# A change to a kernel

A Trainium2 kernel in Tile. Each change is traced through the code before it is run; then its result is given, and at the end why.

## The inputs

From the reference program:

~~~python
D_MODEL = 1024
BATCH = 1
SEQ = 512
DEPTH = 1
N_MEM = 256
A_HEADS = 4
A_HEAD_DIM = 64
A_V_DIM = 2 * A_HEAD_DIM
B_GROUPS = ((128, 1), (512, 4), (2048, 16))
B_HEADS_PER_GROUP = 4
B_HEAD_DIM = 128
C_HEADS = 4
C_HEAD_DIM = 128
N_BRANCHES = 3
BRANCH_WIDTH = 512
D_FF = -(-8 * D_MODEL // (3 * 256)) * 256
Q_BLOCK = 128
EPS = 1e-6
ALIBI_MAX_BIAS = 8.0
A_QK_COLS = A_HEADS * 2 * A_HEAD_DIM
A_V_COLS = A_HEADS * A_V_DIM
B_COLS = len(B_GROUPS) * B_HEADS_PER_GROUP * B_HEAD_DIM
C_Q_COLS = C_HEADS * C_HEAD_DIM
IN_SIZES = (A_QK_COLS, A_QK_COLS, A_V_COLS, B_COLS, B_COLS, B_COLS, C_Q_COLS)
D_IN = sum(IN_SIZES)
DEPTH_2 = 2
CHUNK = 64
D_MIX = D_MODEL
D_A = D_MIX // 2
D_B = D_MIX - D_A
HGRN_KDIM = 128
HGRN_HEADS = D_A // HGRN_KDIM
HGRN_VDIM = D_A // HGRN_HEADS
POOL_WINDOWS = (2, 4, 8, 16)
POOL_GROUPS = len(POOL_WINDOWS)
POOL_CH = D_B // POOL_GROUPS
D_IN_2 = 4 * D_A + D_B
D_FF_2 = ((8 * D_MODEL // 3) + 127) // 128 * 128
XA_HEADS = 4
def setup_inputs(seed=0):
    out = dict(first_inputs(seed))
    for name, value in second_inputs(seed + 1).items():
        if name != "x":
            out[name + "_2"] = value
    return out
def setup_inputs(seed=0):
    import zlib
    import numpy as np
    out = dict(_drawn_inputs(seed))
    spreads = {}
    factors = {'b_gate': 8.0,
     'a_q_norm': 4.396,
     'a_k_norm': 4.758,
     'a_lambda_k1': 8.0,
     'a_lambda_q2': 8.0,
     'a_subln': 4.902,
     'b_q_norm': 8.0,
     'b_k_norm': 8.0,
     'mem_norm': 8.0,
     'c_q_norm': 8.0,
     'c_k_norm': 8.0,
     'norm_ffn': 2.847,
     'xa_norm_2': 5.387,
     'mem_norm_2': 3.686,
     'ffn2_norm_2': 4.833}
    for name, (base, spread) in spreads.items():
        noise = np.random.default_rng([zlib.crc32(name.encode()), seed]).standard_normal(out[name].shape)
        drawn = base * np.exp(spread * noise) if base else spread * noise
        out[name] = __import__('jax').numpy.asarray(drawn.astype(out[name].dtype))
    for name, factor in factors.items():
        out[name] = (out[name] * factor).astype(out[name].dtype)
    return out
~~~

## The kernel

This version passes the check below. Parts that the changes do not touch are left out, as marked.

~~~python
from contextlib import ExitStack
import numpy as np
import concourse.bass as bass
import concourse.tile as tile
from concourse import mybir
F32 = mybir.dt.float32
F32R = mybir.dt.float32r
U32 = mybir.dt.uint32
I32 = mybir.dt.int32
U8 = mybir.dt.uint8
AF = mybir.ActivationFunctionType
ALU = mybir.AluOpType
AX = mybir.AxisListType
T, D, F, M = 512, 1024, 2816, 256
FT = F // 128
EPS = 1e-6
NEG = -1.0e30
FGROUPS = ((0, 8), (8, 8), (16, 6))
POOLW = (2, 4, 8, 16)
COLS = [
    ("norm_mix", 8), ("mem_norm", 8), ("norm_ffn", 8), ("b_gate", 24),
    ("a_q_norm", 1), ("a_k_norm", 1), ("a_subln", 1), ("b_q_norm", 1), ("b_k_norm", 1),
# ... lines 23 to 27 left out
COL = {}
NCOL = 0
# ... lines 30 to 32 left out
def wstat(w):
    k, m = w.shape
    return np.ascontiguousarray(
        w.reshape(k // 128, 128, m // 128, 128).transpose(2, 1, 0, 3)
    ).reshape(m // 128, 128, k)
def wmov(w):
    k, m = w.shape
    return np.ascontiguousarray(w.reshape(k // 128, 128, m).transpose(1, 0, 2)).reshape(128, -1)
# ... lines 41 to 85 left out
def constants():
# ... lines 87 to 111 left out
    return {
        "bias_a": ba, "bias_b": bb, "masks": mk.reshape(128, 448), "cinv": ci,
        "ident": np.eye(128, dtype=np.float32),
    }
class Job:
    def __init__(self, gen):
        self.gen, self.done, self.res = gen, False, None
    def step(self):
        try:
            return next(self.gen)
        except StopIteration as e:
            self.done, self.res = True, e.value
            return 0.0
class Jobs:
    def __init__(self):
        self.queue, self.late = [], []
    def add(self, gen):
        j = Job(gen)
        self.queue.append(j)
        return j
    def defer(self, after, gen):
        j = Job(gen)
        self.late.append([after, j])
        return j
    def step(self):
        if self.late and (self.late[0][0] <= 0 or not self.queue):
            j = self.late.pop(0)[1]
            while not j.done:
                j.step()
            return 0.0
        if not self.queue:
            return None
        j = self.queue[0]
        t = j.step()
        if j.done:
            self.queue.pop(0)
        for l in self.late:
            l[0] -= t
        return t
    def pump(self, us):
        while us > 0:
            t = self.step()
            if t is None:
                return
            us -= t
    def need(self, *jobs):
        for j in jobs:
            while not j.done:
                self.step()
    def weave(self, gen, scale=1.0):
        while True:
            try:
                gap = next(gen)
            except StopIteration as e:
                return e.value
            self.pump(gap * scale)
class Builder:
    def __init__(self, ctx, tc, t, out, dbg=None, plan=None):
        self.tc, self.nc, self.t, self.out, self.dbg = tc, tc.nc, t, out, dbg or {}
        p = lambda name, bufs, **k: ctx.enter_context(tc.tile_pool(name=name, bufs=bufs, **k))
        PS = bass.MemoryType.PSUM
        self.const = p("const", 1)
        self.wpool = p("wpool", 3)
        self.s4 = p("s4", S4)
        self.wk = p("wk", 2)
        self.st = p("st", 4)
        self.jobs = Jobs()
        self.plan, self.used, self.fetched = plan, [], []
        self.keep = p("dram", 1, space=bass.MemoryType.DRAM).tile([2, 8, 128, 512], F32, name="keep")
        self.pmm = p("pmm", 4, space=PS)
        self.po = p("po", 1, space=PS)
        self.ps = p("ps", 3, space=PS)
    def pair(self, name):
        return self.s4.tile([128, 2, 512], F32R, tag="s4", name=name)
    def f4(self, name, shape=(128, 1024)):
        return self.s4.tile(list(shape), F32, tag="s4", name=name)
    def r4(self, name, shape=(128, 1024)):
        return self.s4.tile(list(shape), F32R, tag="s4", name=name)
    def zt(self, name):
        return self.wk.tile([128, 1024], F32, tag="z", name=name, bufs=NZ)
    def ptile(self, name, shape):
        return self.wk.tile(list(shape), F32R, tag="pt", name=name, bufs=NPT)
    def f2(self, name, n=512):
        return self.wk.tile([128, 528], F32, tag="f2", name=name, bufs=NF2)[:, :n]
    def stat(self, name, n=16):
        return self.st.tile([128, n], F32, tag="stat", name=name, bufs=16)
    def astat(self, name):
        return self.st.tile([128, 16], F32, tag="astat", name=name, bufs=8)
    def bank(self, name, n=512):
        return self.pmm.tile([128, n], F32, tag="mm", name=name)
    def sbank(self, name, n=512):
        return self.ps.tile([128, n], F32, tag="ps", name=name)
    def col(self, name, i=0):
        c = COL[name] + i
        return self.cols[:, c:c + 1]
    def split(self, hi, lo, src, scale=None):
        nc = self.nc
        if scale is None:
            nc.scalar.copy(hi, src)
            nc.vector.tensor_tensor(lo, src, hi.bitcast(F32), op=ALU.subtract)
        else:
            nc.scalar.activation(hi, src, AF.Copy, scale=scale)
            nc.vector.scalar_tensor_tensor(lo, src, scale, hi.bitcast(F32), op0=ALU.mult, op1=ALU.subtract)
    def mm3(self, out, ah, al, bh, bl, start, stop):
        mm = self.nc.tensor.matmul
        mm(out, ah, bh, start=start, stop=False)
        mm(out, ah, bl, start=False, stop=False)
        mm(out, al, bh, start=False, stop=stop)
    def wload(self, name, *idx, cols=None):
        key = (name, idx, cols)
        self.used.append(key)
        if self.plan is None:
            return self.wfetch(key)
        n = len(self.used)
        assert self.plan[n - 1] == key
        while len(self.fetched) < min(n + AHEAD, len(self.plan)):
            self.fetched.append(self.wfetch(self.plan[len(self.fetched)]))
        return self.fetched[n - 1]
    def wfetch(self, key):
# ... lines 231 to 237 left out
        raw = self.wpool.tile([128, 1024], F32, tag="wraw", name="wraw", bufs=WRAW)
        hi = self.wpool.tile([128, 1024], F32R, tag="whi", name="whi", bufs=WHL)
        lo = self.wpool.tile([128, 1024], F32R, tag="wlo", name="wlo", bufs=WHL)
# ... lines 241 to 243 left out
    def rsqrt(self, y, v, n):
        nc = self.nc
        h = self.stat("rs_h")[:, :n]
        t = self.stat("rs_t")[:, :n]
        nc.vector.tensor_scalar(h, v, -0.5, None, op0=ALU.mult)
        nc.vector.tensor_scalar(y.bitcast(U32), v.bitcast(U32), 1, None, op0=ALU.logical_shift_right)
        nc.vector.tensor_scalar(y.bitcast(I32), y.bitcast(I32), -1, 0x5F3759DF, op0=ALU.mult, op1=ALU.add)
        for _ in range(3):
            nc.vector.tensor_tensor(t, y, y, op=ALU.mult)
            nc.vector.tensor_tensor(t, t, h, op=ALU.mult)
            nc.vector.scalar_tensor_tensor(y, t, 1.5, y, op0=ALU.add, op1=ALU.mult)
    def colsum_rsqrt(self, sq, nt, ones):
        nc = self.nc
        ps = self.sbank("ms")
        for b in range(nt):
            nc.tensor.matmul(ps[:, b:b + 1], sq[:, b * 128:(b + 1) * 128], ones, start=True, stop=True)
        v = self.stat("ms_v")[:, :nt]
        nc.vector.tensor_scalar(v, ps[:, :nt], EPS, None, op0=ALU.add)
        r = self.st.tile([128, 4], F32, tag="rt", name="rt", bufs=6)
        self.rsqrt(r[:, :nt], v, nt)
        return r
    def bcast(self, r, nt):
        nc = self.nc
        ps = self.sbank("bc")
        for b in range(nt):
            nc.tensor.matmul(ps[:, b * 128:(b + 1) * 128], r[:, b:b + 1].to_broadcast([128, 128]), self.ident,
                             start=True, stop=True)
        o = self.wk.tile([128, 512], F32, tag="rb", name="rb", bufs=2)
        nc.scalar.copy(o[:, :nt * 128], ps[:, :nt * 128])
        return o
    def sumsq(self, xs, n, add=None):
        nc = self.nc
        add = add or nc.gpsimd
        acc = self.f2("acc", n)
        for k in range(8):
            if k == 0:
                nc.scalar.activation(acc, xs[k], AF.Square)
            else:
                s = self.f2("sq")[:, :n]
                nc.scalar.activation(s, xs[k], AF.Square)
                add.tensor_tensor(acc, acc, s, op=ALU.add)
        return acc
    def gained(self, xs, norm, off, n=512):
# ... lines 287 to 292 left out
        else:
            for k in range(0, 8, 2):
                h = self.s4.tile([128, 2, 2, n], F32R, tag="s4", name=f"m{k}")
# ... lines 296 to 299 left out
    def prep(self, xs, norm, off=0):
        h = self.gained(xs, norm, off)
        r = self.colsum_rsqrt(self.sumsq(xs, 512), 4, self.onesD)
        return h, r, self.bcast(r, 4)
    def gemm_fm(self, out, w, hs, order=None, base=0, start=True, stop=True):
        order = order or range(len(hs))
        wh, wl = w
        for n, k in enumerate(order):
            s = slice((base + k) * 128, (base + k + 1) * 128)
            self.mm3(out, wh[:, s], wl[:, s], hs[k][0], hs[k][1],
                     start=start and n == 0, stop=stop and n == len(order) - 1)
    def gemm_tm(self, outs, wsrc, n, hs):
        mm = self.nc.tensor.matmul
        step = 2
# ... lines 314 to 324 left out
    def load_x(self):
        xs = self.xtiles("x")
        for k in range(8):
            self.nc.sync.dma_start(out=xs[k], in_=self.t["x"][k])
        return xs
    def xtiles(self, name):
        ts = [self.f4(name, (128, 2, 512)) for _ in range(4)]
        return [ts[k // 2][:, k % 2] for k in range(8)]
    def dump(self, name, aps):
        if name in self.dbg:
            for n, ap in enumerate(aps):
                self.nc.sync.dma_start(out=self.dbg[name][n], in_=ap)
    def setup(self):
        nc, t = self.nc, self.t
        c = self.const
        self.ident = c.tile([128, 128], F32, name="ident")
        self.cols = c.tile([128, NCOL], F32, name="cols")
        nc.scalar.dma_start(out=self.cols, in_=t["cols"])
        nc.scalar.dma_start(out=self.ident, in_=t["ident"])
        self.cinv = c.tile([128, 64], F32, name="cinv")
        self.masks = c.tile([128, 576], U8, name="masks")
        self.ones = c.tile([128, 128], F32, name="ones")
        nc.vector.memset(self.ones, 1.0)
        self.onesD = c.tile([128, 1], F32, name="onesD")
        nc.vector.memset(self.onesD, 1.0 / D)
        self.ones128 = c.tile([128, 1], F32, name="ones128")
        nc.vector.memset(self.ones128, 1.0 / 128)
        self.one = self.ones[:, 0:1]
        d = c.tile([128, 48], F32, name="derived")
        self.gqa, self.gsub, self.gqb, self.gqc, self.nlam = (d[:, n:n + 1] for n in range(5))
# ... lines 355 to 358 left out
        self.bgh = c.tile([128, 24], F32, name="bgh")
        b = COL["b_gate"]
        nc.vector.tensor_scalar(self.bgh, self.cols[:, b:b + 24], 0.5, None, op0=ALU.mult)
        self.hnh = c.tile([128, 8], F32, name="hnh")
# ... lines 363 to 365 left out
    def setup_lam(self):
        nc, d = self.nc, self.d
        l = COL["a_lambda_q1"]
        pr = d[:64, 8:10]
        nc.vector.tensor_tensor(pr[:, 0:1], self.cols[:64, l:l + 1], self.cols[:64, l + 1:l + 2], op=ALU.mult)
        nc.vector.tensor_tensor(pr[:, 1:2], self.cols[:64, l + 2:l + 3], self.cols[:64, l + 3:l + 4], op=ALU.mult)
        ps = self.sbank("lam")
        nc.tensor.matmul(ps[:, :2], self.ones[:64], pr, start=True, stop=True)
        nc.scalar.activation(d[:, 10:12], ps[:, :2], AF.Exp)
        nc.vector.tensor_scalar(self.nlam, d[:, 10:11], d[:, 11:12], 0.2, op0=ALU.subtract, op1=ALU.add)
        nc.vector.tensor_scalar(self.nlam, self.nlam, -1.0, None, op0=ALU.mult)
    def setup_lb(self):
# ... lines 378 to 383 left out
        c = self.const.tile([128, 12, 4], F32, name="lbt")
        l = COL["lb_logits_2"]
        a0, a1 = self.cols[:, l:l + 4], self.cols[:, l + 4:l + 8]
        mx, e0, e1, s, r, lb, om, ln1, ln2, g, df, w = (c[:, n] for n in range(12))
# ... lines 388 to 400 left out
        for src, dst in ((lb, ln1), (om, ln2)):
# ... lines 402 to 406 left out
        self.om, self.lnlb, self.lnom, self.lndf = om, ln1, ln2, df
# ... lines 408 to 428 left out
    def headnorm(self, R, nseg, w):
        nc = self.nc
        sq = self.f4("sqr")
        n = nseg * w
        nc.gpsimd.tensor_tensor(sq[:, :n], R, R, op=ALU.mult)
        v = self.stat("hn_v")[:, :nseg]
        nc.vector.tensor_reduce(v, sq[:, :n].rearrange("p (a b) -> p a b", a=nseg), axis=AX.X, op=ALU.add)
        nc.vector.tensor_scalar(v, v, 1.0 / w, EPS, op0=ALU.mult, op1=ALU.add)
        f = self.stat("hn_f")[:, :nseg]
        self.rsqrt(f, v, nseg)
        r3 = R.rearrange("p (a b) -> p a b", a=nseg)
        nc.vector.tensor_tensor(r3, r3, f[:, :, None].to_broadcast([128, nseg, w]), op=ALU.mult)
    def unit(self, u, h, r, gq, gk, seg):
        nc = self.nc
        b = [self.bank("pu", 384) for _ in range(4)]
        yield from self.gemm_tm(b, ("units", u), 384, h)
        R = self.f4("R", (128, 4, 256))
        v = self.pair("v")
        for tt in range(4):
            ts = slice(tt * 128, tt * 128 + 128)
            nc.scalar.activation(R[:, tt], b[tt][:, :256], AF.Copy, scale=r[:, tt:tt + 1])
            self.split(v[:, 0, ts], v[:, 1, ts], b[tt][:, 256:], r[:, tt:tt + 1])
        self.headnorm(R.rearrange("p a b -> p (a b)"), 1024 // seg, seg)
        def late():
            out = []
            for e, g in ((0, gq), (1, gk)):
                ps = self.sbank("tr")
                for tt in range(4):
                    nc.tensor.transpose(ps[:, tt * 128:(tt + 1) * 128], R[:, tt, e * 128:(e + 1) * 128], self.ident)
                qk = self.pair("qk")
                self.split(qk[:, 0], qk[:, 1], ps, g)
                out.append(qk)
            yield 0.5
            return out
        j = self.jobs.defer(9.0, late())
        return j, v
    def unit_res(self, job):
        self.jobs.need(job)
        late, v = job.res
        self.jobs.need(late)
        return late.res[0], late.res[1], v
    def unit_rms_fm(self, po, dst, gcol, extra=None):
        nc = self.nc
        sq = self.f2("osq")
        nc.scalar.activation(sq, po, AF.Square)
        yield 1.0
        r = self.colsum_rsqrt(sq, 4, self.ones128)
        yield 2.0
        rb = self.bcast(r, 4)
        o = self.f2("on")
        nc.vector.scalar_tensor_tensor(o, po, gcol, rb, op0=ALU.mult, op1=ALU.mult)
        if extra is not None:
            nc.gpsimd.tensor_tensor(o, o, extra, op=ALU.mult)
        self.split(dst[:, 0], dst[:, 1], o)
    def staged(self, n, *stages):
        for t in range(n + len(stages) - 1):
            for i in range(len(stages) - 1, -1, -1):
                if 0 <= t - i < n:
                    yield stages[i](t - i)
    def attn_a(self, hd, u):
        nc = self.nc
        q, k, v = u
        bias = self.f4("bias")
        nc.sync.dma_start(out=bias[:, :896], in_=self.t["bias_a"][hd])
        po = self.po.tile([128, 512], F32, tag="po", name="po")
        zs, pts = {}, {}
        def scores(r):
# ... lines 496 to 498 left out
            for c in range(2):
                cp = slice(c * 64, c * 64 + 64)
                s = self.sbank("s")
                self.mm3(s, q[cp, 0, qs], q[cp, 1, qs], k[cp, 0], k[cp, 1], True, True)
                nc.vector.tensor_tensor_reduce(
                    out=z[:, c * 512:(c + 1) * 512], in0=s, in1=bias[:, (3 - r) * 128:(3 - r) * 128 + 512],
                    scale=1.0, scalar=-3.0e38, op0=ALU.add, op1=ALU.max, accum_out=m[:, c:c + 1])
            nc.vector.tensor_scalar(m[:, 2:4], m[:, 0:2], -1.0, None, op0=ALU.mult)
            for c in range(2):
# ... lines 508 to 514 left out
        def turn(r):
            z = zs.pop(r)
            if r % 2 == 0:
                pts[r // 2] = self.ptile("pt", (128, 2, 4, 256))
            pt, c = pts[r // 2], slice(r % 2 * 128, r % 2 * 128 + 128)
            tr = self.sbank("tr")
            for kt in range(4):
                ks = slice(kt * 128, kt * 128 + 128)
                nc.tensor.transpose(tr[:, ks], z[:, ks], self.ident)
            self.split(pt[:, 0, :, c], pt[:, 1, :, c], tr.rearrange("p (a b) -> p a b", a=4))
            return 1.0
        def pv(r):
            if r % 2 == 0:
                return 0.0
            qs = slice((r - 1) * 128, (r + 1) * 128)
            pt = pts.pop(r // 2)
            for kt in range(4):
                ks = slice(kt * 128, kt * 128 + 128)
                self.mm3(po[:, qs], v[:, 0, ks], v[:, 1, ks], pt[:, 0, kt], pt[:, 1, kt], kt == 0, kt == 3)
            return 1.0
        yield from self.staged(4, scores, turn, pv)
        o = self.pair("oa")
        yield from self.unit_rms_fm(po, o, self.gsub)
        return o[:, 0], o[:, 1]
    def attn_b(self, j, us):
        nc = self.nc
        bias = self.f4("bias")
        nc.sync.dma_start(out=bias[:, :896], in_=self.t["bias_b"][j, :, :896])
        bias2 = self.f2("bias2", 256)
        nc.sync.dma_start(out=bias2, in_=self.t["bias_b"][j, :, 896:])
        po = self.po.tile([128, 512], F32, tag="po", name="po")
        (q1, k1, v1), (q2, k2, v2), (q3, k3, v3) = us
        zs, pts, p2s = {}, {}, {}
        def scores(r):
            qs = slice(r * 128, r * 128 + 128)
            z = zs[r] = self.zt("z")
            m = self.astat("m")
            s1, s2 = self.sbank("s1"), self.sbank("s2", 256)
            self.mm3(s1, q1[:, 0, qs], q1[:, 1, qs], k1[:, 0], k1[:, 1], True, True)
            self.mm3(s2[:, :128], q2[:, 0, qs], q2[:, 1, qs], k2[:, 0, qs], k2[:, 1, qs], True, True)
            self.mm3(s2[:, 128:], q3[:, 0, qs], q3[:, 1, qs], k3[:, 0, qs], k3[:, 1, qs], True, True)
            nc.vector.tensor_tensor_reduce(
                out=z[:, :512], in0=s1, in1=bias[:, (3 - r) * 128:(3 - r) * 128 + 512],
                scale=1.0, scalar=-3.0e38, op0=ALU.add, op1=ALU.max, accum_out=m[:, 0:1])
            nc.vector.tensor_tensor_reduce(
                out=z[:, 512:768], in0=s2, in1=bias2,
                scale=1.0, scalar=-3.0e38, op0=ALU.add, op1=ALU.max, accum_out=m[:, 1:2])
            nc.vector.tensor_scalar(m[:, 2:3], m[:, 0:1], m[:, 1:2], -1.0, op0=ALU.max, op1=ALU.mult)
            nc.scalar.activation(z[:, :768], z[:, :768], AF.Exp, bias=m[:, 2:3], accum_out=m[:, 3:4])
# ... lines 564 to 566 left out
        def turn(r):
            z = zs.pop(r)
            if r % 2 == 0:
                pts[r // 2] = self.ptile("pt", (128, 2, 4, 256))
            pt, c = pts[r // 2], slice(r % 2 * 128, r % 2 * 128 + 128)
            p2 = p2s[r] = self.wk.tile([128, 2, 256], F32R, tag="pt2", name="pt2", bufs=3)
            t1, t2 = self.sbank("t1"), self.sbank("t2", 256)
# ... lines 574 to 579 left out
        def pv(r):
# ... lines 581 to 588 left out
            for rr in (r - 1, r):
                p2 = p2s.pop(rr)
                qs = slice(rr * 128, rr * 128 + 128)
                for e, v in ((0, v2), (1, v3)):
                    c = slice(e * 128, e * 128 + 128)
                    self.mm3(po[:, qs], v[:, 0, qs], v[:, 1, qs], p2[:, 0, c], p2[:, 1, c], False, rr == r and e == 1)
            return 1.0
        yield from self.staged(4, scores, turn, pv)
        o = self.pair("ob")
        self.split(o[:, 0], o[:, 1], po)
        return o[:, 0], o[:, 1]
    def attn_mem(self, score, pvs, sc=None):
        nc = self.nc
        z = self.zt("z")
        m = self.astat("m")
        z3 = z.rearrange("p (a b) -> p a b", a=4)
        for qp in range(2):
            s = self.sbank("s")
            for e in range(2):
                score(s[:, e * 256:(e + 1) * 256], 2 * qp + e)
            q2 = slice(2 * qp, 2 * qp + 2)
            nc.vector.tensor_reduce(m[:, q2], s.rearrange("p (a b) -> p a b", a=2), axis=AX.X, op=ALU.max)
            if sc is None:
                nc.vector.tensor_scalar(m[:, 4 + 2 * qp:6 + 2 * qp], m[:, q2], -1.0, None, op0=ALU.mult)
            else:
                nc.vector.scalar_tensor_tensor(m[:, 4 + 2 * qp:6 + 2 * qp], m[:, q2], -1.0, sc[:, q2],
                                               op0=ALU.mult, op1=ALU.mult)
            for e in range(2):
                qt = 2 * qp + e
                nc.scalar.activation(z[:, qt * 256:(qt + 1) * 256], s[:, e * 256:(e + 1) * 256], AF.Exp,
                                     bias=m[:, 4 + qt:5 + qt], scale=1.0 if sc is None else sc[:, qt:qt + 1],
                                     accum_out=m[:, 8 + qt:9 + qt])
            nc.vector.reciprocal(m[:, 12 + 2 * qp:14 + 2 * qp], m[:, 8 + 2 * qp:10 + 2 * qp])
            for qt in (2 * qp, 2 * qp + 1):
                nc.vector.tensor_scalar(z3[:, qt], z3[:, qt], m[:, 12 + qt:13 + qt], None, op0=ALU.mult)
            yield 1.0
        yield 1.0
        pt = self.ptile("pt", (128, 2, 2, 512))
        for mt in range(2):
            tr = self.sbank("tr")
            for qt in range(4):
                nc.tensor.transpose(tr[:, qt * 128:(qt + 1) * 128], z3[:, qt, mt * 128:(mt + 1) * 128], self.ident)
            self.split(pt[:, 0, mt], pt[:, 1, mt], tr)
            yield 1.0
        outs = []
        for vt in pvs:
            po = self.po.tile([128, 512], F32, tag="po", name="po")
            for mt in range(2):
                self.mm3(po, vt[mt][0], vt[mt][1], pt[:, 0, mt], pt[:, 1, mt], mt == 0, mt == 1)
            o = self.pair("om")
            self.split(o[:, 0], o[:, 1], po)
            outs.append((o[:, 0], o[:, 1]))
            yield 1.0
        return outs
    def load_mem(self, src):
        ms = []
        for k in range(0, 8, 4):
            m = self.f4("mem", (128, 4, 256))
            for e in range(4):
                self.nc.sync.dma_start(out=m[:, e], in_=src[k + e])
                ms.append(m[:, e])
        return ms
    def gate_pre(self, g, d, h, rb, th):
        pg = self.bank("pg")
        wg = self.wload("wgate", g * 8 + d)
        self.gemm_fm(pg, wg, h, order=range(4), stop=False)
        yield 2.6
        self.gemm_fm(pg, wg, h, order=range(4, 8), start=False)
        tg = self.f2("tg")
        self.nc.vector.tensor_tensor(tg, pg, rb, op=ALU.mult)
        self.nc.scalar.activation(th, tg, AF.Tanh, bias=self.bgh[:, g * 8 + d:g * 8 + d + 1], scale=0.5)
        yield 2.6
    def gate(self, g, d, o, h, rb, acc, first, th=None):
        nc = self.nc
        if th is None:
            th = self.f2("th")
            yield from self.gate_pre(g, d, h, rb, th)
        pb = self.bank("pb")
        self.gemm_fm(pb, self.wload("wbranch", g, d), o)
        a = acc[d // 2][:, d % 2]
        if first:
            nc.vector.scalar_tensor_tensor(a, th, 1.0, pb, op0=ALU.add, op1=ALU.mult)
        else:
            tb = self.f2("tb")
            nc.vector.scalar_tensor_tensor(tb, th, 1.0, pb, op0=ALU.add, op1=ALU.mult)
            nc.gpsimd.tensor_tensor(a, a, tb, op=ALU.add)
        yield 2.6
    def block1(self):
        nc, t, J = self.nc, self.t, self.jobs
# ... lines 678 to 684 left out
        K = self.f4("K", (128, 2, 512))
# ... lines 686 to 698 left out
        for hp in range(2):
            ps = self.sbank("tr")
            for e in range(2):
                for mt in range(2):
                    nc.tensor.transpose(ps[:, e * 256 + mt * 128:e * 256 + mt * 128 + 128],
                                        K[:, mt, (2 * hp + e) * 128:(2 * hp + e + 1) * 128], self.ident)
            kp = self.pair("ck")
            self.split(kp[:, 0], kp[:, 1], ps, self.col("c_k_norm"))
            ck.append(kp)
        r = self.colsum_rsqrt(self.sumsq(xs, 512), 4, self.onesD)
        rb = self.bcast(r, 4)
# ... lines 710 to 713 left out
        for e in range(2):
            R = self.f4("Rq", (128, 2, 512))
            for n in range(2):
                tt = 2 * e + n
                nc.scalar.activation(R[:, n], b[tt], AF.Copy, scale=r[:, tt:tt + 1])
            self.headnorm(R.rearrange("p a b -> p (a b)"), 8, 128)
            Rs.append(R)
        gk = self.col("a_k_norm")
        ua = [J.add(self.unit(n, h, r, self.gqa, gk, 64)) for n in range(2)]
        self.setup_lam()
        J.pump(10.0)
        def attn_c(i):
            ps = self.sbank("tr")
            for tt in range(4):
                nc.tensor.transpose(ps[:, tt * 128:(tt + 1) * 128], Rs[tt // 2][:, tt % 2, i * 128:(i + 1) * 128], self.ident)
            cq = self.pair("cq")
            self.split(cq[:, 0], cq[:, 1], ps, self.gqc)
            kp, ko = ck[i // 2], (i % 2) * 256
            yield 1.0
            def score(out, qt):
                qs = slice(qt * 128, qt * 128 + 128)
                self.mm3(out, cq[:, 0, qs], cq[:, 1, qs], kp[:, 0, ko:ko + 256], kp[:, 1, ko:ko + 256], True, True)
            vs = slice(i * 128, i * 128 + 128)
            return (yield from self.attn_mem(score, [[(v[:, 0, vs], v[:, 1, vs]) for v in cv]]))
        oc, oa, ob = [], [], []
        for i in range(4):
            oc += J.weave(attn_c(i), GC)
        acc = [self.f4("acc", (128, 2, 512)) for _ in range(4)]
        gates = lambda g, d, o, first, th=None: J.add(self.gate(g, d, o, h, rb, acc, first, th))
        ubs = {}
        unit_b = lambda n: J.add(self.unit(4 + n, h, r, self.gqb, self.col("b_k_norm"), 128))
        for n in range(4):
            u = self.unit_res(ua[n])
            gates(2, 2 * n, oc, True)
            if n < 2:
                ua.append(J.add(self.unit(n + 2, h, r, self.gqa, gk, 64)))
            else:
                ubs[n - 2] = unit_b(n - 2)
            gates(2, 2 * n + 1, oc, True)
            oa.append(J.weave(self.attn_a(n, u), GA))
        ubs[2] = unit_b(2)
        ths, ga, pre = [], iter(range(8)), iter(range(8))
        def th_next():
            d = next(pre)
            if d % 2 == 0:
                self.tp = self.f4("th", (128, 2, 512))
            ths.append(self.tp[:, d % 2])
            J.add(self.gate_pre(1, d, h, rb, ths[d]))
        for j in range(4):
            for _ in range((3, 2, 3, 0)[j]):
                gates(0, next(ga), oa, False)
            if j == 3:
                th_next()
                th_next()
            us = [self.unit_res(ubs[3 * j + g]) for g in range(3)]
            if j < 3:
                for g in range(3):
                    ubs[3 * j + 3 + g] = unit_b(3 * j + 3 + g)
            else:
                for _ in range(4):
                    th_next()
            ob.append(J.weave(self.attn_b(j, us), GB))
        self.dump("oa", [a[0].bitcast(F32) for a in oa])
        self.dump("ob", [a[0].bitcast(F32) for a in ob])
        self.dump("oc", [a[0].bitcast(F32) for a in oc])
        ah = []
        for d in range(8):
            J.need(gates(1, d, ob, False, ths[d] if d < len(ths) else None))
            p = self.pair("ah")
            self.split(p[:, 0], p[:, 1], acc[d // 2][:, d % 2])
            ah.append((p[:, 0], p[:, 1]))
        xn = self.xtiles("xn")
        for d in range(8):
            xo = self.f2("xo")
            nc.sync.dma_start(out=xo, in_=t["x"][d])
            p = self.bank("po")
            self.gemm_fm(p, self.wload("wout", d), ah)
            v = lambda a: a.rearrange("p (r s) -> p r s", r=4)
# ... lines 792 to 794 left out
    def mix(self, xs, l):
# ... lines 796 to 800 left out
        Q = [self.f4("Q") for _ in range(2)]
        Z = [self.f4("Z") for _ in range(2)]
        P = [None, None]
        for dst, m0 in ((Z, 4), (Q, 0)):
# ... lines 805 to 808 left out
        L = [self.f4("L") for _ in range(2)]
        K = [self.f4("K") for _ in range(2)]
# ... lines 811 to 818 left out
        P = Z
# ... lines 820 to 834 left out
        J = self.jobs
        V, G, ob = [None] * 4, [None] * 2, [None] * 4
        def values():
            b = [self.bank("pi") for _ in range(4)]
            yield from self.gemm_tm(b, ("wmixi", l), 512, h)
            for n in range(4):
                v = V[n] = self.pair("v")
                self.split(v[:, 0], v[:, 1], b[n], r[:, n:n + 1])
        def gate(m):
            if m % 2 == 0:
                G[m // 2] = self.f4("G")
            p = self.bank("pg")
            wg = self.wload("wmix", l, 8 + m)
            self.gemm_fm(p, wg, h, order=range(4), stop=False)
            yield 2.6
            self.gemm_fm(p, wg, h, order=range(4, 8), start=False)
            tg, th = self.f2("tg"), self.f2("th")
            tt(tg, p, rb, op=ALU.mult)
            act(th, tg, AF.Tanh, scale=0.5)
            stt(G[m // 2][:, (m % 2) * 512:(m % 2 + 1) * 512], th, 1.0, tg, op0=ALU.add, op1=ALU.mult)
            yield 2.6
# ... lines 856 to 859 left out
        def pool(j):
# ... lines 861 to 869 left out
            tt(u[:, 16:], p, rb, op=ALU.mult)
            cur, step = u, 1
            for n in range(j + 1):
                nx = pads[1 + n % 2]
                lo = 2 * step - 1
                nc.gpsimd.tensor_tensor(nx[:, lo:], cur[:, lo:], cur[:, lo - step:528 - step], op=ALU.add)
                cur, step = nx, 2 * step
            y = self.f2("y")
            stt(y, cur[:, 16:], 1.0 / win, u[:, 16:], op0=ALU.mult, op1=ALU.subtract)
            tt(cur[:, 16:32], cur[:, 16:32], self.cinv[:, j * 16:(j + 1) * 16], op=ALU.mult)
            tt(y[:, :16], cur[:, 16:32], u[:, 16:32], op=ALU.subtract)
            yp = self.pair("yp")
            self.split(yp[:, 0], yp[:, 1], y)
            yield 2.6
            def late():
                p = self.bank("pp")
                ws = slice(j * 128, j * 128 + 128)
                self.mm3(p, wp[:, 0, ws], wp[:, 1, ws], yp[:, 0], yp[:, 1], True, True)
                o = self.pair("ob")
                self.split(o[:, 0], o[:, 1], p, self.col("pool_scale_2", l * 4 + j))
                ob[j] = (o[:, 0], o[:, 1])
                yield 0.7
            return J.defer(8.0, late())
        jv = J.add(values())
        jg = [J.add(gate(m)) for m in range(4)]
        jp = [J.add(pool(j)) for j in range(3)]
        jm = J.add(self.mem_prep(l))
        jp.append(J.add(pool(3)))
        jkv = J.add(self.mem_kv(l, jm))
        oa = []
        for e in range(2):
            oa += J.weave(self.hgrn(e, Q[e], K[e], P[e], V, G, l, jv, jg), GH)
        J.need(jv, *jg, *jp)
        J.need(*[j.res for j in jp])
        J.need(jkv)
        self.dump(f"oa_{l}", [a[0].bitcast(F32) for a in oa])
        self.dump(f"ob_{l}", [a[0].bitcast(F32) for a in ob])
        return oa + ob, jkv.res
    def mix_out(self, o, l):
        nc = self.nc
        xs = self.xtiles("x")
        for d in range(8):
            xo = self.f2("xo")
            nc.sync.dma_start(out=xo, in_=self.keep[l, d])
            p = self.bank("pd")
            self.gemm_fm(p, self.wload("wout2", l, d), o, order=(4, 5, 6, 7, 0, 1, 2, 3))
            nc.vector.tensor_tensor(xs[d], p, xo, op=ALU.add)
        return xs
    def hgrn(self, e, q, k, P, V, Gs, l, jv, jg):
        nc = self.nc
        act, tt = nc.scalar.activation, nc.vector.tensor_tensor
        S = self.f4("S")
        nc.gpsimd.memset(S, 0.0)
        AT = self.zt("AT").rearrange("p (a b) -> p a b", a=8)
# ... lines 924 to 928 left out
        qh, ql = (self.wk.tile([128, 1024], F32R, tag="z", name=n, bufs=NZ) for n in ("qh", "ql"))
        self.split(qh, ql, q)
        for c in range(2):
            ps = self.sbank("dg")
            for b in range(4):
                s = slice((c * 4 + b) * 128, (c * 4 + b + 1) * 128)
                self.mm3(ps[:, b * 128:(b + 1) * 128], kt[0][0][:, s], kt[0][1][:, s], qh[:, s], ql[:, s], True, True)
            nc.vector.copy_predicated(AT[:, 4 * c:4 * c + 4], self.masks[:, None, 448:].to_broadcast([128, 4, 128]),
                                      ps.rearrange("p (a b) -> p a b", a=4))
        yield 1.0
        def halves(a, hs):
            v = a.rearrange("p (g c) -> p g c", c=2 * hs)
            return v[:, :, :hs], v[:, :, hs:]
        X = []
        for n in range(9):
# ... lines 944 to 965 left out
            if n < 7:
                for b in range(8):
                    s, c = slice(b * 128, b * 128 + 128), slice(b * 64, b * 64 + 64)
                    self.mm3(ps[:, c], kk[0][:, s], kk[1][:, s], qc[:, 0, c], qc[:, 1, c], True, True)
                at = AT.rearrange("p a (g c) -> p a g c", c=2 * hs)[:, :, :, hs:]
                mk = self.masks[:, None, n * 64:(n + 1) * 64].to_broadcast([128, 8, 64])
                nc.vector.copy_predicated(at, mk.rearrange("p a (g c) -> p a g c", c=hs),
                                          ps.rearrange("p (a g c) -> p a g c", a=8, c=hs))
            elif n == 7:
                for b in range(4):
                    s = slice(b * 128, b * 128 + 128)
                    self.mm3(ps[:, s], kc[:, 0, s], kc[:, 1, s], qc[:, 0, s], qc[:, 1, s], True, True)
                x = self.pair("x1")
                self.split(x[:, 0], x[:, 1], ps)
                X.append(x)
            else:
                for c in range(2):
                    if c:
                        ps = self.sbank("lv")
                    for b in range(2):
                        s, ts = slice(c * 256 + b * 128, c * 256 + b * 128 + 128), slice(c * 256, c * 256 + 256)
                        self.mm3(ps[:, b * 256:(b + 1) * 256], kc[:, 0, s], kc[:, 1, s], qc[:, 0, ts], qc[:, 1, ts],
                                 True, True)
                    x = self.pair("x2")
                    self.split(x[:, 0], x[:, 1], ps)
                    X.append(x)
            if n < 8:
                G_ = 1024 // (2 * hs)
                nc.gpsimd.tensor_tensor(Sl, Sl, Pr[:, :, hs - 1:hs].to_broadcast([128, G_, hs]), op=ALU.add)
                tt(Pr, Pr, Pl[:, :, hs - 1:hs].to_broadcast([128, G_, hs]), op=ALU.add)
            yield 1.0
        ah, al = self.r4("ah", (128, 8, 128)), self.r4("al", (128, 8, 128))
        self.split(ah, al, AT)
        self.jobs.need(jv)
        yield 1.0
        outs = []
        for c in range(2):
            po = self.po.tile([128, 512], F32, tag="po", name="po")
            vs = slice((2 * e + c) * 128, (2 * e + c + 1) * 128)
            for b in range(4):
                bs = slice(b * 128, b * 128 + 128)
                x1 = slice((2 * c + b // 2) * 128, (2 * c + b // 2 + 1) * 128)
                src = [(b, ah[:, 4 * c + b], al[:, 4 * c + b])]
                if b % 2:
                    src.append((b - 1, X[0][:, 0, x1], X[0][:, 1, x1]))
                if b >= 2:
                    for n in range(2):
                        x2 = slice(n * 256 + (b - 2) * 128, n * 256 + (b - 1) * 128)
                        src.append((n, X[1 + c][:, 0, x2], X[1 + c][:, 1, x2]))
                for n, (sb, hi, lo) in enumerate(src):
                    self.mm3(po[:, bs], V[sb][:, 0, vs], V[sb][:, 1, vs], hi, lo, n == 0, n == len(src) - 1)
            o = self.pair("oh")
            n = l * 4 + 2 * e + c
            self.jobs.need(jg[2 * e + c])
            yield from self.unit_rms_fm(po, o, self.hnh[:, n:n + 1], Gs[e][:, c * 512:(c + 1) * 512])
            outs.append((o[:, 0], o[:, 1]))
        return outs
    def mem_stats(self):
        nc = self.nc
        mem = self.load_mem(self.t["mem2"])
        r = self.colsum_rsqrt(self.sumsq(mem, M), 2, self.onesD)
        self.rm2 = self.const.tile([128, 2], F32, name="rm2")
        nc.vector.tensor_copy(self.rm2, r[:, :2])
        self.rmb2 = self.const.tile([128, 256], F32, name="rmb2")
        nc.vector.tensor_copy(self.rmb2, self.bcast(r, 2)[:, :256])
    def mem_prep(self, l):
        mem = self.load_mem(self.t["mem2"])
        yield 0.0
        return self.gained(mem, "mem_norm_2", l * 8, M)
    def mem_kv(self, l, jm):
        nc, t = self.nc, self.t
        mg = jm.res
        ks = []
        for m in range(8):
            if m % 2 == 0:
                kp = self.pair("xk")
            p = self.bank("pk", 256)
            wk = self.wload("xwk", l, m)
# ... lines 1044 to 1049 left out
            self.split(kp[:, 0, c], kp[:, 1, c], tk)
            ks.append((kp[:, 0, c], kp[:, 1, c]))
            yield 1.3
        vs = [[None, None], [None, None]]
# ... lines 1054 to 1061 left out
    def xattn(self, xs, kv, l):
# ... lines 1063 to 1066 left out
        sc = self.st.tile([128, 4], F32, tag="sc", name="sc", bufs=2)
        nc.vector.tensor_scalar(sc, r, 1.0 / 16, None, op0=ALU.mult)
        J = self.jobs
        def query(m):
            p = self.bank("pq")
            wq = self.wload("xwq", l, m)
            self.gemm_fm(p, wq, h, order=range(4), stop=False)
            yield 2.6
            self.gemm_fm(p, wq, h, order=range(4, 8), start=False)
            q = self.pair("xq")
            self.split(q[:, 0], q[:, 1], p)
            yield 2.6
            return q
        jq = [J.add(query(m)) for m in range(8)]
        J.pump(15.0)
        os = []
        for i in range(4):
            J.need(*jq[2 * i:2 * i + 2])
            qs = [j.res for j in jq[2 * i:2 * i + 2]]
            def score(out, qt, qs=qs, i=i):
                s = slice(qt * 128, qt * 128 + 128)
                for c in range(2):
                    self.mm3(out, qs[c][:, 0, s], qs[c][:, 1, s], ks[2 * i + c][0], ks[2 * i + c][1], c == 0, c == 1)
            pvs = []
            for c in range(2):
                o = slice((i % 2) * 256 + c * 128, (i % 2) * 256 + c * 128 + 128)
                pvs.append([(vs[mt][i // 2][:, 0, o], vs[mt][i // 2][:, 1, o]) for mt in range(2)])
            os += J.weave(self.attn_mem(score, pvs, sc), GX)
        for d in range(8):
            p = self.bank("pd")
            self.gemm_fm(p, self.wload("xwo", l, d), os)
            nc.vector.tensor_tensor(xs[d], p, xs[d], op=ALU.add)
    def final(self, xs):
        nc = self.nc
        r = self.colsum_rsqrt(self.sumsq(xs, 512), 4, self.onesD)
        rb = self.bcast(r, 4)
        for k in range(8):
            y = self.f2("y")
            nc.vector.scalar_tensor_tensor(y, xs[k], self.col("final_norm_2", k), rb, op0=ALU.mult, op1=ALU.mult)
            nc.sync.dma_start(out=self.out[k], in_=y)
# ... lines 1107 to 1127 left out
            self.xattn(xs, kv, l)
            self.dump(f"xa_{l}", xs)
            self.ffn(xs, 2 + 2 * l, "ffn2_norm_2", l * 8, 0.5)
            self.dump(f"f2_{l}", xs)
        self.final(xs)
S4 = 28
NZ = 3
NPT = 2
NF2 = 7
WRAW = 3
WHL = 3
AHEAD = 3
TL = True
GA, GB, GC, GH, GX = 2.2, 2.5, 0.9, 3.2, 1.5
class Planned(Exception):
    pass
def build(nc, arrays, phases="all", dbg=()):
    import concourse.bacc as bacc
    def trace(nc, plan):
        t = {}
        for n, a in arrays.items():
            t[n] = nc.dram_tensor(f"in_{n}_dram", a.shape, mybir.dt.from_np(a.dtype), kind="ExternalInput").ap()
        out = nc.dram_tensor("out_0_dram", (8, 128, T), F32, kind="ExternalOutput").ap()
        dt = {n: nc.dram_tensor(f"dbg_{n}", (k, 128, T), F32, kind="ExternalOutput").ap() for n, k in dbg}
        with tile.TileContext(nc, schedule_with_timeline_sim=TL) as tc, ExitStack() as ctx:
            b = Builder(ctx, tc, t, out, dt, plan)
            b.run(phases)
            if plan is None:
                raise Planned(b.used)
    try:
        trace(bacc.Bacc("TRN2", target_bir_lowering=False, num_devices=1), None)
    except Planned as e:
        plan = e.args[0]
    trace(nc, plan)
def kernel(**inputs):
    import concourse.bacc as bacc
    from concourse.bass_utils import run_bass_kernel_spmd
    arrays = layout({k: np.asarray(v) for k, v in inputs.items()})
    nc = bacc.Bacc("TRN2", target_bir_lowering=False, num_devices=1)
    build(nc, arrays)
    res = run_bass_kernel_spmd(nc, [{f"in_{n}_dram": a for n, a in arrays.items()}], core_ids=[0])
    o = res.results[0]["out_0_dram"]
    return np.ascontiguousarray(o.reshape(D, T).T).reshape(1, T, D)
~~~

## The check

Each version is built for the chip and then run in the instruction-level simulator with its race detector on. The run must end, and the outputs must be finite and agree with the reference within bounds. A version can fail by a data race, a semaphore race, a deadlock, NaN or inf, wrong values, a read of memory that it has not written, or a refusal by the build. The simulator fills memory that was never written with NaN and refuses most reads of bytes that still belong to an earlier tile. Tile gives a tile its slot at its first write; tiles of one tag take their slots in the order in which the code first writes them, while other ready work may be reordered; a deadlock over slots is found when the kernel is built.

## Change 1, to the kernel above

~~~diff
--- before.py
+++ after.py
@@ -124,7 +124,7 @@
             return 0.0
 class Jobs:
     def __init__(self):
-        self.queue, self.late = [], []
+        self.queue, self.late, self.tails = [], [], []
     def add(self, gen):
         j = Job(gen)
         self.queue.append(j)
@@ -158,12 +158,26 @@
         for j in jobs:
             while not j.done:
                 self.step()
+    def tail(self, gen):
+        j = Job(gen)
+        self.tails.append(j)
+        return j
+    def step_tails(self):
+        for j in list(self.tails):
+            j.step()
+            if j.done:
+                self.tails.remove(j)
+    def finish(self, scale=1.0):
+        while self.tails:
+            self.step_tails()
+            self.pump(scale)
     def weave(self, gen, scale=1.0):
         while True:
             try:
                 gap = next(gen)
             except StopIteration as e:
                 return e.value
+            self.step_tails()
             self.pump(gap * scale)
 class Builder:
     def __init__(self, ctx, tc, t, out, dbg=None, plan=None):
@@ -178,9 +192,9 @@
         self.jobs = Jobs()
         self.plan, self.used, self.fetched = plan, [], []
         self.keep = p("dram", 1, space=bass.MemoryType.DRAM).tile([2, 8, 128, 512], F32, name="keep")
-        self.pmm = p("pmm", 4, space=PS)
-        self.po = p("po", 1, space=PS)
-        self.ps = p("ps", 3, space=PS)
+        self.pmm = p("pmm", NMM, space=PS)
+        self.po = p("po", NPO, space=PS)
+        self.ps = p("ps", NPS, space=PS)
     def pair(self, name):
         return self.s4.tile([128, 2, 512], F32R, tag="s4", name=name)
     def f4(self, name, shape=(128, 1024)):
@@ -467,19 +481,21 @@
         late, v = job.res
         self.jobs.need(late)
         return late.res[0], late.res[1], v
-    def unit_rms_fm(self, po, dst, gcol, extra=None):
+    def unit_rms_fm(self, po, name, gcol, extra=None):
         nc = self.nc
         sq = self.f2("osq")
         nc.scalar.activation(sq, po, AF.Square)
         yield 1.0
         r = self.colsum_rsqrt(sq, 4, self.ones128)
-        yield 2.0
+        yield 1.0
         rb = self.bcast(r, 4)
         o = self.f2("on")
         nc.vector.scalar_tensor_tensor(o, po, gcol, rb, op0=ALU.mult, op1=ALU.mult)
         if extra is not None:
             nc.gpsimd.tensor_tensor(o, o, extra, op=ALU.mult)
+        dst = self.pair(name)
         self.split(dst[:, 0], dst[:, 1], o)
+        return dst[:, 0], dst[:, 1]
     def staged(self, n, *stages):
         for t in range(n + len(stages) - 1):
             for i in range(len(stages) - 1, -1, -1):
@@ -533,9 +549,7 @@
                 self.mm3(po[:, qs], v[:, 0, ks], v[:, 1, ks], pt[:, 0, kt], pt[:, 1, kt], kt == 0, kt == 3)
             return 1.0
         yield from self.staged(4, scores, turn, pv)
-        o = self.pair("oa")
-        yield from self.unit_rms_fm(po, o, self.gsub)
-        return o[:, 0], o[:, 1]
+        return self.jobs.tail(self.unit_rms_fm(po, "oa", self.gsub))
     def attn_b(self, j, us):
         nc = self.nc
         bias = self.f4("bias")
@@ -622,24 +636,24 @@
             for qt in (2 * qp, 2 * qp + 1):
                 nc.vector.tensor_scalar(z3[:, qt], z3[:, qt], m[:, 12 + qt:13 + qt], None, op0=ALU.mult)
             yield 1.0
-        yield 1.0
-        pt = self.ptile("pt", (128, 2, 2, 512))
-        for mt in range(2):
-            tr = self.sbank("tr")
-            for qt in range(4):
-                nc.tensor.transpose(tr[:, qt * 128:(qt + 1) * 128], z3[:, qt, mt * 128:(mt + 1) * 128], self.ident)
-            self.split(pt[:, 0, mt], pt[:, 1, mt], tr)
+        def tail():
+            pt = self.ptile("pt", (128, 2, 2, 512))
+            for mt in range(2):
+                tr = self.sbank("tr")
+                for qt in range(4):
+                    nc.tensor.transpose(tr[:, qt * 128:(qt + 1) * 128], z3[:, qt, mt * 128:(mt + 1) * 128], self.ident)
+                self.split(pt[:, 0, mt], pt[:, 1, mt], tr)
             yield 1.0
-        outs = []
-        for vt in pvs:
-            po = self.po.tile([128, 512], F32, tag="po", name="po")
-            for mt in range(2):
-                self.mm3(po, vt[mt][0], vt[mt][1], pt[:, 0, mt], pt[:, 1, mt], mt == 0, mt == 1)
-            o = self.pair("om")
-            self.split(o[:, 0], o[:, 1], po)
-            outs.append((o[:, 0], o[:, 1]))
-            yield 1.0
-        return outs
+            outs = []
+            for vt in pvs:
+                po = self.po.tile([128, 512], F32, tag="po", name="po")
+                for mt in range(2):
+                    self.mm3(po, vt[mt][0], vt[mt][1], pt[:, 0, mt], pt[:, 1, mt], mt == 0, mt == 1)
+                o = self.pair("om")
+                self.split(o[:, 0], o[:, 1], po)
+                outs.append((o[:, 0], o[:, 1]))
+            return outs
+        return self.jobs.tail(tail())
     def load_mem(self, src):
         ms = []
         for k in range(0, 8, 4):
@@ -736,14 +750,16 @@
             vs = slice(i * 128, i * 128 + 128)
             return (yield from self.attn_mem(score, [[(v[:, 0, vs], v[:, 1, vs]) for v in cv]]))
         oc, oa, ob = [], [], []
-        for i in range(4):
-            oc += J.weave(attn_c(i), GC)
+        jc = [J.weave(attn_c(i), GC) for i in range(4)]
         acc = [self.f4("acc", (128, 2, 512)) for _ in range(4)]
         gates = lambda g, d, o, first, th=None: J.add(self.gate(g, d, o, h, rb, acc, first, th))
         ubs = {}
         unit_b = lambda n: J.add(self.unit(4 + n, h, r, self.gqb, self.col("b_k_norm"), 128))
         for n in range(4):
             u = self.unit_res(ua[n])
+            if n == 0:
+                J.finish(GC)
+                oc = [j.res[0] for j in jc]
             gates(2, 2 * n, oc, True)
             if n < 2:
                 ua.append(J.add(self.unit(n + 2, h, r, self.gqa, gk, 64)))
@@ -760,6 +776,9 @@
             ths.append(self.tp[:, d % 2])
             J.add(self.gate_pre(1, d, h, rb, ths[d]))
         for j in range(4):
+            if j == 0:
+                J.finish(GA)
+                oa = [a.res for a in oa]
             for _ in range((3, 2, 3, 0)[j]):
                 gates(0, next(ga), oa, False)
             if j == 3:
@@ -899,6 +918,8 @@
         oa = []
         for e in range(2):
             oa += J.weave(self.hgrn(e, Q[e], K[e], P[e], V, G, l, jv, jg), GH)
+        J.finish(GH)
+        oa = [j.res for j in oa]
         J.need(jv, *jg, *jp)
         J.need(*[j.res for j in jp])
         J.need(jkv)
@@ -996,10 +1017,8 @@
             yield 1.0
         ah, al = self.r4("ah", (128, 8, 128)), self.r4("al", (128, 8, 128))
         self.split(ah, al, AT)
-        self.jobs.need(jv)
-        yield 1.0
-        outs = []
-        for c in range(2):
+        def tail(c):
+            self.jobs.need(jv)
             po = self.po.tile([128, 512], F32, tag="po", name="po")
             vs = slice((2 * e + c) * 128, (2 * e + c + 1) * 128)
             for b in range(4):
@@ -1014,12 +1033,10 @@
                         src.append((n, X[1 + c][:, 0, x2], X[1 + c][:, 1, x2]))
                 for n, (sb, hi, lo) in enumerate(src):
                     self.mm3(po[:, bs], V[sb][:, 0, vs], V[sb][:, 1, vs], hi, lo, n == 0, n == len(src) - 1)
-            o = self.pair("oh")
             n = l * 4 + 2 * e + c
             self.jobs.need(jg[2 * e + c])
-            yield from self.unit_rms_fm(po, o, self.hnh[:, n:n + 1], Gs[e][:, c * 512:(c + 1) * 512])
-            outs.append((o[:, 0], o[:, 1]))
-        return outs
+            return (yield from self.unit_rms_fm(po, "oh", self.hnh[:, n:n + 1], Gs[e][:, c * 512:(c + 1) * 512]))
+        return [self.jobs.tail(tail(c)) for c in range(2)]
     def mem_stats(self):
         nc = self.nc
         mem = self.load_mem(self.t["mem2"])
@@ -1091,7 +1108,9 @@
             for c in range(2):
                 o = slice((i % 2) * 256 + c * 128, (i % 2) * 256 + c * 128 + 128)
                 pvs.append([(vs[mt][i // 2][:, 0, o], vs[mt][i // 2][:, 1, o]) for mt in range(2)])
-            os += J.weave(self.attn_mem(score, pvs, sc), GX)
+            os.append(J.weave(self.attn_mem(score, pvs, sc), GX))
+        J.finish()
+        os = [o for j in os for o in j.res]
         for d in range(8):
             p = self.bank("pd")
             self.gemm_fm(p, self.wload("xwo", l, d), os)
@@ -1137,8 +1156,9 @@
 WRAW = 3
 WHL = 3
 AHEAD = 3
+NMM, NPS, NPO = 4, 3, 1
 TL = True
-GA, GB, GC, GH, GX = 2.2, 2.5, 0.9, 3.2, 1.5
+GA, GB, GC, GH, GX = 2.4, 3.0, 0.9, 3.2, 3.0
 class Planned(Exception):
     pass
 def build(nc, arrays, phases="all", dbg=()):
~~~

### Trace

1. Hunks in order.
- `Jobs.__init__`: adds list `tails`. No buffers.
- `tail`, `step_tails`, `finish`; `weave` calls `step_tails()` after each `next(gen)`. Alters issue order on all engines.
- Pools take `NMM, NPS, NPO`, set to 4, 3, 1: PSUM tags "mm", "ps", "po".
- `unit_rms_fm`: takes a name, allocates `dst` (tag "s4") late and returns the pair; second gap 2.0 becomes 1.0. Tags "f2", "ps", "rt", "stat", "rb", "s4".
- `attn_a`: the norm of `po` becomes a tail, result "oa".
- `attn_mem`: `pt`, "tr", `po`, "om" move into a tail of two steps.
- `block1`: `jc` jobs, `finish(GC)` at n == 0, `finish(GA)` at j == 0.
- `mix`: `finish(GH)` after both `hgrn` weaves, then `oa` takes the results.
- `hgrn`: per-c loop becomes two tails.
- `xattn`: jobs, `finish()`, then flattening.
- Constants: `NMM, NPS, NPO`; GA 2.4, GB 3.0, GX 3.0.

2. PSUM space. Every "mm", "ps" and "po" tile is at most 512 fp32 = 2 KiB, one bank. 4 + 3 + 1 = 8 banks, and the Trainium skill gives 8 per partition. It fits, with exactly one slot for `po`.

3. Does `step_tails` handle removal? It iterates `list(self.tails)` and removes from the real list. `finish` loops until the list is empty. `pump` returns when the queue is empty, so `finish` ends at trace time. A tail that calls `jobs.need` steps queued or late jobs, which are different generators from the woven one and from the tails, so no generator is re-entered. Closed.

4. `attn_mem` from `attn_c`. For i = 0 the tail is registered when the weave ends. In weave i = 1, the first `next` runs through `cq` up to its `yield 1.0`; then tail step 1 writes `pt` and both "tr" banks. The second `next` (qp = 0) is followed by tail step 2: `po` matmuls, then `self.split(o[:, 0], o[:, 1], po)`. All uses of `po` lie in one step, so the next `po` comes after them in code order. The tail's `z` is still read while the next `z` is written: two live against `NZ = 3`. The tail of i = 3 waits for `J.finish(GC)`, placed before the first `gates(2, ...)` and before `attn_a` takes its `z`. `oc = [j.res[0] for j in jc]` is four (hi, lo) tuples, the shape that `gemm_fm` indexes. Closed.

5. `attn_a`. Its tail has three steps: Square; column sum; broadcast, product and split. Does the next head write `po` before the old one is read for the last time? `staged(4, scores, turn, pv)`: t = 0 yields once (`scores(0)`), t = 1 twice (`turn(0)`, `scores(1)`). These three yields run all three tail steps. `pv(0)` at t = 2 returns without writing, and `pv(1)` at t = 3 writes `po` first. So the old `po` has issued its last read, `scalar_tensor_tensor(o, po, gcol, rb, ...)`, three stages earlier. The last head is ended by `J.finish(GA)` before `gates(0, ...)` uses `oa` and before `attn_b` writes its own `po`. Part of `scores` is left out; the yields are set by `staged` and do not depend on it. Closed.

6. `unit_rms_fm` with `dst` late: `split` writes hi, then lo, before the return; operands are unchanged. Who reads the pair? Only `gates` and later GEMMs, after a `finish`. Closed.

7. `xattn`. `attn_mem` has no yield before qp = 0, so for i = 1 the tail of i = 0 steps after qp = 0 and after qp = 1. It holds two heads' `po` one after the other inside one step, each read out before the next. `finish()` precedes `os = [o for j in os for o in j.res]`, giving 8 tuples. Closed.

8. `hgrn`. `return [self.jobs.tail(tail(c)) for c in range(2)]` registers two tails together. Do they advance one after the other or in lockstep? `step_tails` steps every tail in the list once per call, so in lockstep. Weave e = 1: after the first `next`, the code order is:
- tail 0, step 1: `po0` matmuls; `osq0` (tag "f2") by Square of `po0`.
- tail 1, step 1: `po1 = self.po.tile(... tag="po")`, its matmuls; `osq1` (tag "f2") by Square of `po1`.
- second call: tail 0 writes bank `ms0` (tag "ps"), tail 1 writes `ms1` from `osq1`.
- third call: tail 0 writes bank `bc0` (tag "ps"), `rb0`, then `on0` (tag "f2") by the product that reads `po0`; tail 1 likewise.

9. When can `po1` take a slot? `NPO` is 1, so only after the last accessor of `po0`. That accessor is tail 0's step 3: `nc.vector.scalar_tensor_tensor(o, po, gcol, rb, op0=ALU.mult, op1=ALU.mult)`, later in the code than `po1`'s matmuls. Could reordering of ready work save it? Tail 0's column sum needs only `osq0` as data, and `ms0` precedes `ms1`. Two further links must be tested.

10. Link through "f2". `osq1` precedes `on0` in first-write order within one tag. `osq1` needs `po1` to be written; `po1` needs `po0` to be free; `po0` is freed only by the instruction whose output is `on0`; `on0` may be first written only after `osq1`. That is a closed ring of four. Seven "f2" slots do not break it, since the link is order and not count.

11. Link through "ps". `ms1` precedes `bc0` in code order. `ms1` reads `osq1`, hence `po1`, hence the release of `po0`, hence `rb0`, hence `bc0`, which stands behind `ms1`. A second ring, independent of the first; three banks do not help.

12. Could `need` or `pump` between the calls finish tail 0 earlier? `need(jv)` and `need(jg[...])` step queue and late jobs only; `pump` does the same; nothing but `step_tails` advances a tail. For e = 1, `finish(GH)` also calls `step_tails`, with its own pair in lockstep. The earlier code ran c = 0 to its end before allocating c = 1's `po`; that sequence is what went. Left-out lines in `hgrn` do not alter the order of these tails.

13. Weighing. The remaining hunks order their tails before use. The ring in `hgrn` is fixed by code order, one `po` slot and first-write order per tag, so it occurs on every schedule, and slot deadlocks are found while building, ahead of any simulated values. Data races or stale reads would need the schedule to get past this point. The forecast is a deadlock over the `po` slot between the two `hgrn` tails.

Verdict before the run: it deadlocks (chance of passing: 5 in 100).

### Result

The version deadlocked.

~~~text
DeadlockException: Deadlock detected!
Tile po_12862 (needed by I-12863, InstMatmult from kernel.py::231) is waiting for a slot of tag 'po' (without tag= or offset=, a tile's tag is its name) of pool 'po' (bufs=1); all of that tag's slots are held by po_12829.
Tile whi_13178 (needed by I-13181, InstTensorCopy from kernel.py::224) is waiting for a slot of tag 'whi' (without tag= or offset=, a tile's tag is its name) of pool 'wpool' (bufs=3); all of that tag's slots are held by whi_12738, whi_12897, whi_13058.
Tile wraw_13368 (needed by I-13371, InstDMACopy from kernel.py::255) is waiting for a slot of tag 'wraw' (without tag= or offset=, a tile's tag is its name) of pool 'wpool' (bufs=3); all of that tag's slots are held by wraw_13177, wraw_13212, wraw_13294.
If the tiles on a line above must be live at the same time, raise bufs= for their tag or give some of them another tag.
  line 1187, in kernel: build(nc, arrays)
  line 1181, in build: trace(nc, plan)
  line 1172, in trace: with tile.TileContext(nc, schedule_with_timeline_sim=TL) as tc, ExitStack() as ctx:
~~~

## Trying a fix

Steps 8 to 11 found it: po_12862 is `po1`, po_12829 is `po0`, bufs=1 is `NPO`; the `whi` and `wraw` lines are other waiters. Lockstep tails need two `po` slots, so one bank must come from "ps", because `gemm_tm` fills four "mm" banks together.

~~~diff
--- before.py
+++ after.py
@@ -1157,5 +1157,5 @@
 WHL = 3
 AHEAD = 3
-NMM, NPS, NPO = 4, 3, 1
+NMM, NPS, NPO = 4, 2, 2
 TL = True
 GA, GB, GC, GH, GX = 2.4, 3.0, 0.9, 3.2, 3.0
~~~

With two slots, `po1` no longer waits for `on0`, which opens both rings; the first pair ends well before the second is registered. PSUM stays at 4 + 2 + 2 = 8 banks. Printed code holds at most two "ps" banks at once, as `s1`, `s2` or `t1`, `t2`. Left-out lines might hold three, and the 28 "s4" slots, with old `X`, `ah` and `al` living into the next weave, might hide another deadlock. A pass is likelier. Chance of passing: 82 in 100.

The patched version passed the check.

The pass confirms that two "ps" banks suffice and that neither the left-out lines nor "s4" hid another deadlock; nothing ran on a chip. The patch cures both rings and keeps the tails in lockstep, giving up the third "ps" bank. That `gemm_tm` fills four banks leans on left-out lines, though `unit` and `values` do pass it four. One tail running both halves in turn, in `hgrn`, was not tested.

## Why change 1 failed

A slot is held until the last access of its tile, and tiles of one tag are first written in code order; both come from Tile, and the message shows the holder. Before the change, the loop over `c` ran `unit_rms_fm` to its end before it took the next `po`, so one slot was enough. The weave factors do not bear on it.

On a chip. The build stops while the instructions are being ordered, so no program exists and nothing reaches a chip.

The trace in hindsight. Steps 8 to 11 decided it: the lockstep order, the single `po` slot, and the rings through "f2" and "ps". Two steps err in a detail. Step 6 holds for the build that was checked, since `kernel` leaves `dbg` empty; with debugging on, `self.dump("oa", ...)` and the `oa_{l}` dump would read the pairs too, also after the `finish`. Step 7 is false in "two heads' `po`": the two `pvs` of one `attn_mem` call are the two 128-column halves (`c`) of one head's values; each is still read out before the next. Step 4 is false in code order where it says that the tail's `z` is still read while the next `z` is written: tail step 1 issues all the transposes of `z3` before the second `next`, in which the next head's `z` is first written, so the slot count is safe anyway. The patched version keeps `step_tails` as the trace read it, so its pass bears out the outcomes of steps 4, 5 and 7 under lockstep stepping, though with two `po` slots and not one. Step 2's sum changes only in its split and still comes to 8 banks. The trace named no second fault, and the run showed none.

To carry over. When work that ran to its end in turn is split into generators stepped in lockstep, write out the interleaved first writes per tag. Where more tiles of a tag are in use than it has slots, check that the last access of the tile that holds the slot does not itself wait, through data or through the first-write order of another tag, for the tile that is to take the slot. If it does, give the tag enough slots or run the generators in turn.
